# A change to a kernel

A Trainium2 kernel in raw Bass. Each change is traced through the code before it is run; then its result is given, and at the end why.

## The inputs

From the reference program:

~~~python
D_MODEL = 1024
BATCH = 1
SEQ = 512
DEPTH = 2
GRID_W = 64
CTX_LEN = 256
HEAD_DIM = 64
N_HEADS_TOTAL = D_MODEL // HEAD_DIM
A_HEADS = N_HEADS_TOTAL // 2
A_KV_HEADS = A_HEADS // 4
A_REP = A_HEADS // A_KV_HEADS
B_HEADS = N_HEADS_TOTAL // 4
C_HEADS = N_HEADS_TOTAL // 4
DIFF_DIM = HEAD_DIM // 2
WIN_H_MAX = 8
WIN_W = 16
Q_BLOCK = 128
FFN_DIM = ((8 * D_MODEL // 3 + 127) // 128) * 128
ROPE_THETA = 10000.0
EPS = 1e-6
IN_SIZES = (A_HEADS * HEAD_DIM, A_KV_HEADS * HEAD_DIM, A_KV_HEADS * HEAD_DIM,
            B_HEADS * HEAD_DIM, B_HEADS * HEAD_DIM, B_HEADS * HEAD_DIM,
            C_HEADS * HEAD_DIM, C_HEADS * HEAD_DIM, C_HEADS * HEAD_DIM)
IN_COLS = A_HEADS * HEAD_DIM + 2 * A_KV_HEADS * HEAD_DIM + 3 * B_HEADS * HEAD_DIM + 3 * C_HEADS * HEAD_DIM
CHUNK = 64
QBLOCK = 128
MIX_WIDTH = D_MODEL
CONV_WIDTH = MIX_WIDTH // 4
CONV_K = 3
ATT_WIDTH = (MIX_WIDTH - CONV_WIDTH) // 2
DSA_HEADS = ATT_WIDTH // HEAD_DIM
ROPE_DIM = HEAD_DIM // 4
def setup_inputs(seed=0):
    out = dict(first_inputs(seed))
    for name, value in second_inputs(seed + 1).items():
        if name != "x":
            out[name + "_2"] = value
    return out
def setup_inputs(seed=0):
    import zlib
    import numpy as np
    out = dict(_drawn_inputs(seed))
    spreads = {}
    factors = {'b_ada': 3.048,
     'g_norm1': 8.0,
     'gq_a': 8.0,
     'gk_a': 8.0,
     'gq_b': 8.0,
     'gk_b': 8.0,
     'rpb_b': 8.0,
     'gq_c': 8.0,
     'gk_c': 8.0,
     'lambda_q1': 8.0,
     'lambda_k1': 8.0,
     'lambda_q2': 8.0,
     'lambda_k2': 6.825,
     'g_subln': 21.672,
     'g_norm2': 8.0,
     'conv_b': 8.0,
     'rel_bias_2': 3.241}
    for name, (base, spread) in spreads.items():
        noise = np.random.default_rng([zlib.crc32(name.encode()), seed]).standard_normal(out[name].shape)
        drawn = base * np.exp(spread * noise) if base else spread * noise
        out[name] = __import__('jax').numpy.asarray(drawn.astype(out[name].dtype))
    for name, factor in factors.items():
        out[name] = (out[name] * factor).astype(out[name].dtype)
    return out
~~~

## The kernel

This version passes the check below. Parts that the changes do not touch are left out, as marked.

~~~python
import math
from contextlib import ExitStack
import numpy as np
import concourse.bass as bass
from concourse import mybir
F32 = mybir.dt.float32
F32R = mybir.dt.float32r
I32 = mybir.dt.int32
ALU = mybir.AluOpType
ACT = mybir.ActivationFunctionType
AX = mybir.AxisListType
P = 128
D = 1024
KT = D // P
SEQ = 512
# ... lines 16 to 33 left out
NRAW = 3
NSPLIT = 3
AHEAD = 2
# ... lines 37 to 74 left out
def param_columns():
    cols, n = {}, 0
    for name, rows in (("b_ada", 2 * 48), ("g_norm1", 16), ("g_norm2", 16), ("conv_w", 2 * 3 * 2 * FT),
                       ("conv_b", 2 * 2 * FT), ("conv_w_2", 2 * 3 * 2), ("ln1_g_2", 16), ("ln1_b_2", 16),
                       ("ln2_g_2", 16), ("ln2_b_2", 16), ("ln3_g_2", 16), ("ln3_b_2", 16), ("c", 8),
                       ("c_ctx", 8), ("gains", 14)):
        cols[name] = (n, rows)
# ... lines 82 to 86 left out
def weight_chunks():
    chunks, ids = [], {}
    def add(key, name, layer, k0, nk, pieces):
        ids.setdefault(key, []).append(len(chunks))
        chunks.append((name, layer, k0, nk, pieces))
# ... lines 92 to 99 stand in the diff
                add(("qkv", s, l), "w_in", l, 0, KT, tile["pieces"])
        for s in streams(l):
# ... lines 102 to 105 left out
        for s in streams(l):
            for step in ffn_steps(GROUPS_1, 2):
                if step[0] == "up":
                    _, g, j, part = step
                    add(("ffn", s, l), "w_up", l, 0, KT, cols(part * FFN + (GROUPS_1[g][0] + j) * P))
                else:
                    _, g, n = step
                    add(("ffn", s, l), "w_down", l, GROUPS_1[g][0], GROUPS_1[g][1], cols(n * P))
    for l in range(DEPTH):
# ... lines 115 to 124 left out
        for step in ffn_steps(GROUPS_2, 1):
            if step[0] == "up":
                _, g, j, _ = step
                add(("ff", l), "w_ff1_2", l, 0, KT, cols((GROUPS_2[g][0] + j) * P))
            else:
# ... lines 130 to 142 stand in the diff
GROUPS_1 = [(0, 8), (8, 8), (16, 6)]
GROUPS_2 = [(0, 8), (8, 8), (16, 8), (24, 8)]
def ffn_steps(groups, parts):
    steps = []
# ... lines 147 to 168 left out
        tiles.append(dict(kind="v", col=n * P, pieces=[(0, P, c)]))
# ... lines 170 to 175 left out
def aux_before(tiles, j):
    before = [m for m in range(j) if m % 2 == j % 2 and ("blk" in tiles[m] or is_value(tiles[m]))]
    return before[-1] if before else None
def mixer_tiles():
    t = [dict(kind="qk", slot=4 + m, rope=2, scale=1.0, pieces=[(0, P, 1280 + P * m)]) for m in range(2)]
    t.append(dict(kind="qk", slot=6, rope=2, scale=1.0, pieces=[(32 * j, 32, 1536) for j in range(4)]))
    t.append(dict(kind="dv", pieces=[(0, 64, 1216), (64, 64, 1568)]))
    t += [dict(kind="qk", slot=m, rope=0, scale=0.125, pieces=[(0, P, 768 + P * m)]) for m in range(3)]
    t.append(dict(kind="qk", slot=3, rope=0, scale=1.0, pieces=[(0, 64, 1152), (64, 64, 1152)]))
    t += [dict(kind="plain", slot=13 + m, scale=1.0, pieces=[(0, P, P * m)]) for m in range(6)]
    t += [dict(kind="plain", slot=7 + m, scale=0.125, pieces=[(0, P, 1576 + P * m)]) for m in range(3)]
    t += [dict(kind="plain", slot=10 + m, scale=1.0, pieces=[(0, P, 1960 + P * m)]) for m in range(3)]
# ... lines 188 to 198 stand in the diff
    return [n for n in (2 * (step - INDEX_FIRST), 2 * (step - INDEX_FIRST) + 1) if 0 <= n < len(INDEX_STEPS)]
def index_rounds(step):
# ... lines 201 to 205 left out
def build(nc, A, out, counts):
# ... lines 207 to 212 left out
    def mark(name, key, by=1):
        totals[name] = totals.get(name, 0) + by
        assert (name, key) not in marked, (name, key)
        marked.add((name, key))
        counts[name, key] = totals[name]
        return sems[name], by
    def at(name, key):
        if strict:
            return sems[name], counts[name, key]
        return sems[name], counts.get((name, key), 1)
    marked = set()
    strict = bool(counts)
    with ctx:
        def sb(name, shape, dt=F32, where=ctx):
            return where.enter_context(nc.sbuf_tensor(name, shape, dt))
# ... lines 228 to 231 left out
        RAW = sb("w_raw", [P, NRAW, KT, P])
        WH = sb("w_hi", [P, NSPLIT, KT, P], F32R)
        WL = sb("w_lo", [P, NSPLIT, KT, P], F32R)
        ACC = sb("acc", [P, SEQ])
        RSTD = sb("rstd", [P, SEQ])
        WORK = sb("work", [P, 4 * 768])
        PACK = sb("const_sb", [P, 8 * P + 64 + 2])
        PRM = sb("params", [P, NGRP, P])
# ... lines 240 to 245 stand in the diff
        EPSC = sb("eps_cols", [P, 4])
        NMAX = sb("neg_max", [P, 4])
# ... lines 248 to 252 left out
        PS = ctx.enter_context(nc.psum_tensor("psum", [P, 8, 512], F32))
        IDENT, MEAN, BLK64, BLK32, PAIR, HALF_D, HALF_I, CAUSAL = (PACK[:, i * P:(i + 1) * P] for i in range(8))
        WINDOW = PACK[:, 8 * P:8 * P + 64]
        FREQ = PACK[:, 8 * P + 64:8 * P + 66]
        BLK = (BLK64, BLK32)
# ... lines 258 to 263 stand in the diff
        def prm_range(name, i, n):
            c = PCOL[name][0] + i
            return PRM[:, :, :].rearrange("p g c -> p (g c)")[:, c:c + n]
        ph = ExitStack()
# ... lines 268 to 270 left out
        WA = sb("w_ada_first", [P, 4, KT, 4 * P], where=ph)
        LAMV = ACC[:, P:3 * P].rearrange("p (l a d) -> p l a d", l=2, a=4)
        ph.close()
        ph = ExitStack()
        QK = sb("qk_t", [P, 13, SEQ + CTX], where=ph)
        VN = sb("v_nat", [P, 6, 640], where=ph)
# ... lines 277 to 282 stand in the diff
        GL = sb("hid_lo", [P, 2, 8, SEQ], F32R, where=ph)
        MU = sb("mid_u", [P, 3, SEQ], where=ph)
        MG = sb("mid_g", [P, 3, SEQ], where=ph)
        ph.close()
        ph = ExitStack()
# ... lines 288 to 299 left out
        ph = ExitStack()
# ... lines 301 to 307 left out
        ph = ExitStack()
# ... lines 309 to 312 left out
        for i in range(NRAW):
            sem(f"w_loaded{i}")
# ... lines 315 to 321 stand in the diff
                     "group_turned", "pt_copied_act", "pt_copied_dve", "pv_done", "o_step", "o_squared", "sub_sum",
                     "sub_std", "o_hi", "o_lo", "resid", "mid_ready", "conv_step", "silu_ready", "prod_ready", "hid_hi",
                     "hid_lo", "down_done", "trig_step", "trig_act", "idx_done", "idx_relu", "idx_step",
# ... lines 325 to 330 stand in the diff
                w = A["w_ada"][0, :, i * 4 * P:(i + 1) * 4 * P].rearrange("(k p) n -> p k n", p=P)
# ... lines 332 to 338 stand in the diff
                    for half in range(2):
                        sp.dma_start(RAW[64 * half:64 * half + 64, c % NRAW, 0:4, :],
                                     w[256 * half:256 * half + 256, :].rearrange("(k p) n -> p k n", p=64)).then_inc(
                                         *mark(f"w_loaded{c % NRAW}", (c, half), 16))
# ... lines 343 to 348 stand in the diff
                    sp.dma_start(RAW[:, c % NRAW, 0:nk, dst:dst + width], w).then_inc(
# ... lines 350 to 358 stand in the diff
            k0 = 0 if stream == "x" else SEQ
            vt = range(6) if stream == "x" else range(4, 6)
            steps, turns, groups = [], [], []
            def columns(t):
                return slice(k0 + t * P, k0 + (t + 1) * P)
            def rows(r, n, slot_q, slot_k, t):
                return [(QK[r:r + n, slot_q, columns(t)], QK[r:r + n, slot_k, k0:k0 + nk])]
            def values(col):
                return [[VN[:, j, col + 64 * lane:col + 64 * lane + 64] for j in vt] for lane in range(2)]
# ... lines 368 to 392 left out
        def attention_plan_2(layer):
            steps, turns, groups = [], [], []
# ... lines 395 to 416 left out
        def attention_plan_3(layer):
            steps, turns, groups = [], [], []
            for t in range(4):
                qc = slice(t * P, (t + 1) * P)
                for pair in range(2):
# ... lines 422 to 425 left out
                    turns.append(dict(parts=[(len(steps) - 1, 0), (len(steps) - 1, 1)], v=v, t=t, group=len(groups)))
# ... lines 427 to 433 stand in the diff
                u["after"] = u["parts"][-1][0]
# ... lines 435 to 454 left out
            banks = 0
            for i in range(len(steps) + 4):
# ... lines 457 to 461 left out
                if q is not None:
# ... lines 463 to 465 left out
                    for n, a in enumerate(range(0, len(chunks), 4)):
                        u["fills"].append((banks, a, chunks[a:a + 4], ("pt_copied_act", "pt_copied_dve")[n % 2]))
                        banks += 1
                o = att["ends"].get(i - 1)
# ... lines 470 to 475 stand in the diff
                    att["users"][b] = who
            for g in groups:
# ... lines 478 to 483 stand in the diff
            if i == j:
# ... lines 485 to 490 left out
        def turn_bank(b):
            return 4 + b % 2
        def att_out(att, o, H):
            k = att["groups"][o]["tile"]
# ... lines 495 to 498 left out
        def att_scaled(att):
            if att["S"][0] == "att3":
                return ACC[:, :].rearrange("p (k c) -> p k c", c=P)
            return ACC[:, 0:att["nt"] * P]
        def out_bank(att, o):
# ... lines 504 to 515 stand in the diff
            stage = [0]
            def stage_end():
# ... lines 518 to 520 left out
            def product(out_ap, lhs, rhs, nk):
                for k in range(nk):
                    for n, (a, b) in enumerate(((0, 0), (0, 1), (1, 0))):
                        m = pe.matmul(out_ap, lhs(a, k), rhs(b, k), start=(k == 0 and n == 0),
# ... lines 525 to 531 stand in the diff
                w = weights(c)
                product(out_ap, lambda a, k: w[a][:, k, :], lambda b, k: acts[b][:, k, 0:T], nk).then_inc(
                    *mark("w_used", c))
            H = (HH, HL)
            def turn_in(S, n):
                for i in range(n):
                    for half in range(2):
                        b = (2 * i + half) % 8
                        if 2 * i + half >= 8:
                            pe.wait_ge(*at("turned_taken", (S, 2 * i + half - 8)))
# ... lines 542 to 544 left out
                        m.then_inc(*mark("turned", (S, 2 * i + half)))
# ... lines 546 to 552 left out
                    pe.wait_ge(*at("v_copied" if is_value(tiles[p]) else "blk_std", (S, p)))
            def turn_values(S, j, T):
# ... lines 555 to 567 stand in the diff
                    beside(i - 1)
                    if i < n:
# ... lines 570 to 600 left out
                        pe.wait_ge(*at("resid", (S, n - 4)))
                    tile_t(cs[n], PS[:, lin_bank(n), 0:T], H, T)
# ... lines 603 to 608 stand in the diff
                for i in range(len(steps) + 4):
                    if i < len(steps):
# ... lines 611 to 613 left out
                        for lo in range(0, st["nk"], 512):
                            hi = min(lo + 512, st["nk"])
# ... lines 616 to 622 left out
                    if o is not None and groups[o]["diff"] is not None:
                        b = groups[o]["bank"]
                        pe.wait_ge(*at("o_squared", (S, o)))
                        bank_free(b)
# ... lines 627 to 633 stand in the diff
                            bank_free(b)
                            for n, (lane, kt) in enumerate(chunks):
# ... lines 636 to 640 left out
                                src = att["prob"][steps[j]["slots"][part]]
# ... lines 642 to 646 left out
                    if q is not None:
# ... lines 648 to 651 left out
                        before = o - 1 if att["one_out"] else o - 2
                        if u["first"] and before >= 0:
                            pe.wait_ge(*at("o_step", (S, before, "scaled")))
# ... lines 655 to 662 left out
                        else:
                            for e in range(4):
                                for kt in range(nkt):
                                    m = pe.matmul(PS[:, out_bank(att, o), e * P:(e + 1) * P], u["v"][e][kt],
# ... lines 667 to 672 stand in the diff
                    if o is not None:
                        b = groups[o]["recip_bank"]
                        bank_free(b)
                        for u in turns:
# ... lines 677 to 684 left out
                            else:
                                for lane in range(2):
# ... lines 687 to 692 stand in the diff
                for n, step in enumerate(ffn_steps(groups, parts)):
                    if step[0] == "up":
# ... lines 695 to 701 left out
                    else:
                        _, g, m = step
# ... lines 704 to 719 left out
            for g in range(NGRP):
                m = pe.transpose(PS[:, 6 + g // 4, (g % 4) * P:(g % 4 + 1) * P], PROWS[:, g, :], IDENT)
            m.then_inc(*mark("turned", "params"))
# ... lines 723 to 736 stand in the diff
                for s in ("c", "x"):
                    stat(("n1", s, l), TOKENS[s])
# ... lines 739 to 806 left out
        def _(act):
            stage = [0]
            def stage_end():
                stage[0] += 1
# ... lines 811 to 825 stand in the diff
                         "conv_w": A["conv_w"].rearrange("l t (r p) -> (l t r) p", p=P),
                         "conv_b": A["conv_b"].rearrange("l (r p) -> (l r) p", p=P),
# ... lines 828 to 865 left out
            def project(S, tiles, cs, T, dst, off, beside=lambda i: None):
                n = len(tiles)
                for i in range(n + 1):
                    beside(i - 1)
                    if i < n:
                        split_ahead(cs[i])
                        t = tiles[i]
                        ps = PS[:, lin_bank(i), 0:T]
# ... lines 874 to 877 left out
                                act.wait_ge(*at("v_turned" if is_value(tiles[p]) else "blk_done", (S, p)))
# ... lines 879 to 895 left out
            def attend(att):
                S, steps, turns, groups, PTt = att["S"], att["steps"], att["turns"], att["groups"], att["PT"]
                prob = att["prob"]
                w = att["nt"] * P
                def copy_turned(q, fills):
                    for b, a, chunks, who in fills:
                        if who == "pt_copied_act":
                            act.wait_ge(*at("group_turned", (S, b)))
                            if q >= 2:
                                act.wait_ge(*at("pv_done", (S, q - 2)))
# ... lines 906 to 912 stand in the diff
                    if i < len(steps):
                        st = steps[i]
                        for lane in range(2):
                            act.wait_ge(*at("neg_max", (S, i, lane)))
                            if st["free"][lane] is not None:
# ... lines 918 to 920 left out
                                else:
                                    act.wait_ge(*at("group_turned", (S, turns[j]["fills"][-1][0])))
# ... lines 923 to 956 left out
            def ffn(S, cs, T, l, groups, parts):
# ... lines 958 to 964 left out
                def silu(q):
# ... lines 966 to 1007 left out
            def layer_norm(S, cs=None):
# ... lines 1009 to 1023 left out
                for k in range(KT):
# ... lines 1025 to 1028 left out
                    nc.scalar.activation(HH[:, k, :], XT[:, k, :], ACT.Copy).then_inc(*mark("h_hi", (S, k)))
                stage_end()
            act.dma_start(PACK[:, :], A["const_pack"]).then_inc(*mark("consts_in", "pack", 16))
            for i, name in enumerate(("lambda_q1", "lambda_k1", "lambda_q2", "lambda_k2")):
                for l in range(DEPTH):
                    act.dma_start(LAMV[:, l, i, :], A[name][l:l + 1, :].broadcast_to([P, 32])).then_inc(
# ... lines 1035 to 1038 left out
            for i in range(6):
                src = A["x"][0, i * P:(i + 1) * P, :] if i < 4 else A["ctx"][0, (i - 4) * P:(i - 3) * P, :]
                act.dma_start(XN[:, i, :], src).then_inc(*mark("acts_in", "last" if i == 5 else i, 16))
            act.wait_ge(*at("zeroed", "rel"))
            act.dma_start(RPB_PAD, RPBR[:, :].unsqueeze(1).broadcast_to([120, 64, P])).then_inc(
                *mark("pad_written", "rpb", 16))
            act.dma_start(REL_PAD, RELR[:, :].unsqueeze(1).broadcast_to([12, P, 384])).then_inc(
                *mark("pad_written", "last", 16))
            act.wait_ge(*at("turned_taken", "params"))
# ... lines 1048 to 1057 stand in the diff
                    act.dma_start(ROPE[:, i, :], A["const_rope"][:, i, :]).then_inc(
                        *mark("tab_in", ("rope", l) if i == 3 else (l, i), 16))
                act.wait_ge(*at("pad_written", "last"))
                for part in range(2):
                    for h in range(B_HEADS):
                        row = (l * B_HEADS + h) * 15 + 1 - part
                        act.dma_start(TB[64 * part:64 * part + 64, h, :, :],
                                      bass.AP(RPB_PAD.tensor, row * 64 * P + 63, [[P - 1, 64], [64 * P, 14], [1, 64]])
                                      ).then_inc(*mark("tab_in", ("win", l) if (part, h) == (1, 3) else (l, part, "w", h), 16))
                for s in ("c", "x"):
                    norm(("n1", s, l), XT if s == "x" else CT, TOKENS[s],
                         lambda k: MOD[:, l, k, int(s == "c"):int(s == "c") + 1])
                    project(("qkv", s, l), qkv_tiles(s, l), IDS["qkv", s, l], TOKENS[s], QK, SEQ if s == "c" else 0)
# ... lines 1071 to 1078 stand in the diff
                for s in streams(l):
                    norm(("n2", s, l), XT if s == "x" else CT, TOKENS[s],
# ... lines 1081 to 1083 left out
            for i in range(2):
                act.dma_start(XN[:, i, :], A["mem_2"][0, i * P:(i + 1) * P, :]).then_inc(
                    *mark("mem_in", "last" if i else 0, 16))
            for k in range(KT):
                nc.scalar.activation(HH[:, k, :], XT[:, k, :], ACT.Copy).then_inc(*mark("h_hi", ("x", k)))
            stage_end()
            for l in range(DEPTH):
                if l == 0:
                    act.dma_start(POSI[:, :], A["positions_2"][0:1, :].broadcast_to([P, SEQ])).then_inc(
                        *mark("tab_in", ("pos", l), 16))
                for h in range(6):
                    act.dma_start(TBK[:, h, :], bass.AP(REL_PAD.tensor, (l * 6 + h) * P * 384 + 127, [[383, P], [1, 256]])
                                  ).then_inc(*mark("bias2_in", (l, h), 16))
# ... lines 1097 to 1155 left out
        def _(dve):
# ... lines 1157 to 1161 left out
            def own(name, key, ins):
                ins.then_inc(*mark(name, key))
                dve.wait_ge(*at(name, key))
            def lo(name, key, out_ap, full, hi):
                nc.vector.tensor_tensor(out_ap, full, hi.bitcast(F32), ALU.subtract).then_inc(*mark(name, key))
# ... lines 1167 to 1235 left out
            def residual(S, n, c, ps, k, T, x, gate, scale, prev=None, mean=None):
# ... lines 1237 to 1244 left out
                if mean is not None and k:
                    key = (mean, "mean"), "total" if k == KT - 1 else k
# ... lines 1247 to 1253 left out
            def attend(att):
                S, steps, turns, groups, PTt = att["S"], att["steps"], att["turns"], att["groups"], att["PT"]
                prob = att["prob"]
                w = att["nt"] * P
                for i in range(len(steps) + 5):
                    if i < len(steps):
                        st = steps[i]
                        for lane in range(2):
                            ps = scores(att, i, lane)
                            dve.wait_ge(*at("scores_done", (S, i, lane)))
                            for n, (a, b, bias) in enumerate(st["adds"][lane]):
                                if bias.shape[1] == 1:
                                    ins = nc.vector.tensor_scalar(ps[:, a:b], ps[:, a:b], bias, None, ALU.add)
                                else:
                                    ins = nc.vector.tensor_tensor(ps[:, a:b], ps[:, a:b], bias, ALU.add)
                                own("bias_step", (S, i, lane, n), ins)
                            c = (2 * i + lane) % 4
                            nc.vector.tensor_reduce(NMAX[:, c:c + 1], ps[:, 0:st["nk"]], AX.X, ALU.max,
                                                    negate=True).then_inc(*mark("neg_max", (S, i, lane)))
# ... lines 1273 to 1300 left out
                    if o is not None:
# ... lines 1302 to 1306 left out
                        if S[0] == "att3":
                            r = RSTD[:, 0:2 * P].rearrange("p (a c) -> p a c", a=2).unsqueeze(2).broadcast_to([P, 2, 2, P])
                            ins = nc.vector.tensor_tensor(ACC[:, :].rearrange("p (a b c) -> p a b c", a=2, b=2),
                                                          PS[:, out_bank(att, o), :].rearrange("p (a b c) -> p a b c", a=2, b=2),
                                                          r, ALU.mult)
                        else:
                            ins = nc.vector.tensor_tensor(ACC[:, 0:w], PS[:, out_bank(att, o), 0:w], RSTD[:, 0:w], ALU.mult)
# ... lines 1314 to 1321 left out
                    o = att["ends"].get(i - 4)
                    if o is not None and groups[o]["diff"] is not None:
# ... lines 1324 to 1329 stand in the diff
                def product(q):
                    if parts == 2:
# ... lines 1332 to 1345 left out
                for n, step in enumerate(ffn_steps(groups, parts)):
                    if step[0] == "down":
                        _, g, k = step
# ... lines 1349 to 1353 left out
                    if parts == 2:
                        i = l * 6 * FT + part * FT + q
                        m = (MU, MG)[part]
                        ps = PS[:, lin_bank(up), 0:T]
# ... lines 1358 to 1379 left out
            def layer_norm(S):
# ... lines 1381 to 1387 left out
                for k in range(KT + 1):
                    if k < KT:
                        if k >= 2:
                            dve.wait_ge(*at("x_ready", (S, k - 2)))
# ... lines 1392 to 1397 left out
            nc.vector.memset(PROWS[:, NGRP - 1, :], 0.0).then_inc(*mark("zeroed", "prows"))
            nc.vector.memset(RPBR[:, :], 0.0).then_inc(*mark("zeroed", "rpb"))
            nc.vector.memset(RELR[:, :], 0.0).then_inc(*mark("zeroed", "rows"))
            nc.vector.memset(EPSC[:, 0:1], EPS).then_inc(*mark("zeroed", "eps"))
            nc.vector.memset(EPSC[:, 1:2], LN_EPS).then_inc(*mark("zeroed", "ln_eps"))
            dve.wait_ge(*at("bias_in", "last"))
            nc.vector.tensor_scalar(RELR[:, 0:127], RELR[:, 0:127], RELR[:, 127:128], None, ALU.add).then_inc(
                *mark("zeroed", "rel"))
            dve.wait_ge(*at("turned", "params"))
            nc.vector.tensor_copy(PRM[:, 0:4, :], PS[:, 6, :].rearrange("p (g c) -> p g c", c=P)).then_inc(
                *mark("param_step", "prm"))
            nc.vector.tensor_copy(PRM[:, 4:NGRP, :], PS[:, 7, 0:(NGRP - 4) * P].rearrange("p (g c) -> p g c", c=P)).then_inc(
# ... lines 1410 to 1415 stand in the diff
            prod = ACC[:, 0:128].rearrange("p (l a d) -> p l a d", l=2, a=2)
            for l in range(DEPTH):
                v = LAMV[:, l, :, :].rearrange("p (a b) d -> p a b d", b=2)
                own("param_step", ("lam_prod", l), nc.vector.tensor_tensor(prod[:, l], v[:, :, 0, :], v[:, :, 1, :], ALU.mult))
                nc.vector.tensor_reduce(LAM[:, l, 2:4], prod[:, l], AX.X, ALU.add).then_inc(
                    *mark("param_step", "lam_sum" if l else ("lam_sum", l)))
            dve.wait_ge(*at("param_act", "lam_exp"))
            for l in range(DEPTH):
                lam_init = 0.8 - 0.6 * math.exp(-0.3 * l)
                own("param_step", ("lam_diff", l), nc.vector.tensor_tensor(LAM[:, l, 3:4], LAM[:, l, 1:2], LAM[:, l, 0:1],
                                                                          ALU.subtract))
                own("param_step", ("neg_lam", l), nc.vector.tensor_scalar(LAM[:, l, 2:3], LAM[:, l, 3:4], -lam_init, None,
# ... lines 1428 to 1438 stand in the diff
                    for s in range(2):
                        nc.vector.scalar_tensor_tensor(GMOD[:, l, w, s, :], MOD[:, l, 8 + 24 * w:16 + 24 * w, s], 1.0,
# ... lines 1441 to 1448 stand in the diff
                    si = int(s == "c")
# ... lines 1450 to 1452 left out
                    if si:
                        dve.wait_ge(*at("tab_in", ("win", l)))
                        for h in range(B_HEADS):
                            nc.vector.tensor_tensor(TB[:, h], TB[:, h], WINDOW.unsqueeze(1).broadcast_to([P, 14, 64]),
                                                    ALU.add).then_inc(*mark("bias_step", ("window", l, h)))
                    t0 = 4 if si else 0
                    nt = TOKENS[s] // P
# ... lines 1460 to 1462 left out
                for s in streams(l):
# ... lines 1464 to 1474 stand in the diff
                    stage_end()
# ... lines 1476 to 1488 left out
            for l in range(DEPTH):
# ... lines 1490 to 1517 left out
                def beside(step):
# ... lines 1519 to 1524 left out
                    for n in index_logits(step):
# ... lines 1526 to 1532 left out
                        else:
                            ins = nc.vector.scalar_tensor_tensor(sc, TMP[n % 2][:, 0:nk], w, sc, ALU.mult, ALU.add)
# ... lines 1535 to 1610 left out
~~~

## The check

Each version is built for the chip and then run in the instruction-level simulator with its race detector on. The run must end, and the outputs must be finite and agree with the reference within bounds. A version can fail by a data race, a semaphore race, a deadlock, NaN or inf, wrong values, a read of memory that it has not written, or a refusal by the build. The simulator fills memory that was never written with NaN and refuses most reads of bytes that still belong to an earlier tile.

## Change 1, to the kernel above

~~~diff
--- before.py
+++ after.py
@@ -92,8 +92,8 @@
     def cols(c):
         return [(0, P, c)]
     def ada(key, step):
-        for l, n in ada_beside(key, step):
-            add(("ada", l, n), "w_ada", l, 0, KT, cols(n * P))
+        for l, b, j in ada_beside(key, step):
+            add(("ada", l, b, j), "w_ada", l, 2 * j, 2, [(0, 4 * P, 4 * P * b)])
     for l in range(DEPTH):
         for s in ("c", "x"):
             for tile in qkv_tiles(s, l):
@@ -130,13 +130,16 @@
                 _, g, n = step
                 add(("ff", l), "w_ff2_2", l, GROUPS_2[g][0], GROUPS_2[g][1], cols(n * P))
     return chunks, ids
-ADA_FIRST = 16
+ADA_FIRST = 4
 def ada_beside(key, step):
-    if key == ("att", "c", 0) and step < ADA_FIRST:
-        return [(1, step)]
-    if key[0] == "att" and key[1] == "x" and step < 48 - ADA_FIRST:
-        return [(key[2], ADA_FIRST + step)]
-    return []
+    if key[0] != "att" or key[1] != "x":
+        return []
+    l = key[2]
+    parts = [(l, b, j) for b in range(ADA_FIRST, 12) for j in range(4)]
+    if l == 0:
+        parts += [(1, b, j) for b in range(ADA_FIRST) for j in range(4)]
+        return parts[2 * step:2 * step + 2] if step < 8 else parts[step + 8:step + 9]
+    return parts[step:step + 1]
 def streams(layer):
     return ("x", "c")[:DEPTH - layer]
 TOKENS = {"x": SEQ, "c": CTX}
@@ -188,11 +191,6 @@
     t += [dict(kind="v", col=m * P, pieces=[(0, P, 2344 + P * m)]) for m in range(3)]
     return t
 CHUNKS, IDS = weight_chunks()
-def is_split(c):
-    return CHUNKS[c][0] != "w_ada"
-SPLITS = [c for c in range(len(CHUNKS)) if is_split(c)]
-RANK = {c: r for r, c in enumerate(SPLITS)}
-AFTER_ADA = [c for s, l in (("x", 0), ("c", 0), ("x", 1)) for c in IDS["out", s, l][:AHEAD]]
 INDEX_STEPS = [(t, h) for t in (3, 2, 1) for h in range(8)]
 INDEX_FIRST, CONV_STEP = 5, 17
 def index_logits(step):
@@ -240,6 +238,8 @@
         MOD = sb("mod", [P, DEPTH, 48, 2])
         GMOD = sb("gain_mod", [P, DEPTH, 2, 2, KT])
         SILU = sb("silu_c", [P, KT, 2])
+        SILUS = sb("silu_split", [P, KT, 4], F32R)
+        SEL = sb("sum_split", [4, 2])
         HG = sb("head_gain", [P, 2, len(GAINS)])
         LAM = sb("lam", [P, 2, 4])
         RELC = sb("rel_const", [P, 12])
@@ -258,6 +258,7 @@
         SQ = [WORK[:, 512 * i:512 * i + 512] for i in range(2)]
         TMP = [WORK[:, 1024 + 512 * i:1536 + 512 * i] for i in range(2)]
         PROBS = {width: [WORK[:, width * i:width * (i + 1)] for i in range(4 * 768 // width)] for width in (512, 768)}
+        TMP_ROWS = [WORK[0:4, 512 * b:512 * b + 512] for b in range(ADA_FIRST)]
         def prm(name, i):
             c = PCOL[name][0] + i
             return PRM[:, c // P, c % P:c % P + 1]
@@ -277,6 +278,7 @@
         TB = sb("win_bias", [P, B_HEADS, 14, GRID_W], where=ph)
         ROPE = sb("rope_1", [P, 4, SEQ], where=ph)
         PT = sb("probs_t", [P, 2, 12 * P], where=ph)
+        AROW = sb("ada_rows", [4, 4 * P], where=ph)
         ph.close()
         ph = ExitStack()
         GH = sb("hid_hi", [P, 2, 8, SEQ], F32R, where=ph)
@@ -315,7 +317,7 @@
         for i in range(4):
             sem(f"ada_in{i}")
         for name in ("w_hi", "w_lo", "w_used", "stage_end", "consts_in", "rows_in", "acts_in", "mem_in", "bias_in",
-                     "tab_in", "bias2_in", "pad_written", "zeroed", "x_ready", "ada_ready", "v_turned", "mem_hi_made", "mem_lo_made", "turned", "turned_taken", "param_step", "param_act",
+                     "tab_in", "bias2_in", "pad_written", "zeroed", "x_ready", "ada_ready", "first_hi", "first_lo", "first_used", "ada_rows", "ada_turned", "ada_taken", "v_turned", "mem_hi_made", "mem_lo_made", "turned", "turned_taken", "param_step", "param_act",
                      "ada_done", "sq_ready", "sum_step", "stat_done", "std_ready", "norm_step", "norm_mid", "h_hi", "h_lo",
                      "lin_done", "raw_copied", "raw_squared", "v_copied", "blk_done", "blk_std", "qk_step",
                      "rot_done", "rope_step", "scores_done", "bias_step", "neg_max", "exp_done", "mix_step", "sum_recip", "recip_turned", "recip_copied",
@@ -325,6 +327,8 @@
                      "cv_step", "cv_hi", "out_turned", "out_copied", "out_stored"):
             sem(name)
         block = ctx.enter_context(nc.Block())
+        def wide(slot):
+            return slot.rearrange("p k c -> p (k c)").rearrange("p (k n) -> p k n", n=4 * P)
         @block.sync
         def _(sp):
             for i in range(4):
@@ -332,7 +336,7 @@
                 sp.dma_start(WA[:, i, :, :], w).then_inc(*mark(f"ada_in{i}", "first", 16))
             for c, (name, layer, k0, nk, pieces) in enumerate(CHUNKS):
                 if c >= NRAW:
-                    sp.wait_ge(*at("w_lo" if is_split(c - NRAW) else "w_used", c - NRAW))
+                    sp.wait_ge(*at("w_lo", c - NRAW))
                 if name == "w_out":
                     src = pieces[0][2]
                     w = A[name][layer, :, src:src + P]
@@ -343,6 +347,11 @@
                     sp.dma_start(RAW[:, c % NRAW, 4:KT, :], w[512:D, :].rearrange("(k p) n -> p k n", p=P)).then_inc(
                         *mark(f"w_loaded{c % NRAW}", c, 16))
                     continue
+                if name == "w_ada":
+                    src = pieces[0][2]
+                    w = A[name][layer, k0 * P:(k0 + nk) * P, src:src + 4 * P].rearrange("(k p) n -> p k n", p=P)
+                    sp.dma_start(wide(RAW[:, c % NRAW]), w).then_inc(*mark(f"w_loaded{c % NRAW}", c, 16))
+                    continue
                 for n, (dst, width, src) in enumerate(pieces):
                     w = A[name][layer, k0 * P:(k0 + nk) * P, src:src + width].rearrange("(k p) n -> p k n", p=P)
                     key = c if n == len(pieces) - 1 else (c, n)
@@ -350,9 +359,8 @@
                         *mark(f"w_loaded{c % NRAW}", key, 16))
         def lin_bank(i):
             return i % 4
-        def ada_out(l, n):
-            a = n - ADA_FIRST if n >= ADA_FIRST else n
-            return PS[:, 7, 2 * a:2 * a + 2]
+        def ada_last(S, i):
+            return [(l, b) for l, b, j in ada_beside(S, i) if j == 3] if i >= 0 else []
         def attention_plan_1(stream, layer):
             nt = TOKENS[stream] // P
             nk = SEQ + CTX if stream == "x" else CTX
@@ -427,7 +435,7 @@
                     groups.append(dict(tile=4 * pair, diff=None))
             return finish_plan(("att3", layer), steps, turns, groups, PT3, 1)
         def finish_plan(S, steps, turns, groups, PTt, nt):
-            att = dict(one_out=bool(ada_beside(S, 0)), S=S, steps=steps, turns=turns, groups=groups, PT=PTt, nt=nt)
+            att = dict(one_out=bool(ada_beside(S, 0)), ada_bank={}, S=S, steps=steps, turns=turns, groups=groups, PT=PTt, nt=nt)
             att["wide"] = any(st["nk"] > 512 for st in steps)
             att["prob"] = PROBS[768 if att["wide"] else 512]
             for q, u in enumerate(turns):
@@ -470,6 +478,9 @@
                 if o is not None:
                     groups[o]["recip_bank"] = banks
                     banks += 1
+                for block in ada_last(S, i - 1):
+                    att["ada_bank"][block] = banks
+                    banks += 1
             att["users"] = {}
             for u in turns:
                 for b, _, _, who in u["fills"]:
@@ -478,6 +489,8 @@
                 att["users"][g["recip_bank"]] = "recip_copied"
                 if g["diff"] is not None:
                     att["users"][g["bank"]] = "sub_std"
+            for b in att["ada_bank"].values():
+                att["users"][b] = "ada_taken"
             return att
         def recip_columns(att, u):
             (i, a), (j, _) = u["parts"]
@@ -504,12 +517,11 @@
             return 6 if att["one_out"] else 6 + o % 2
         @block.gpsimd
         def _(pool):
-            for c, (_, _, _, nk, _) in enumerate(CHUNKS):
-                if not is_split(c):
-                    continue
+            for c, (name, _, _, nk, _) in enumerate(CHUNKS):
+                nk = KT if name == "w_ada" else nk
                 pool.wait_ge(*at("w_hi", c))
-                nc.gpsimd.tensor_tensor(WL[:, RANK[c] % NSPLIT, 0:nk, :], RAW[:, c % NRAW, 0:nk, :],
-                                        WH[:, RANK[c] % NSPLIT, 0:nk, :].bitcast(F32), ALU.subtract).then_inc(
+                nc.gpsimd.tensor_tensor(WL[:, c % NSPLIT, 0:nk, :], RAW[:, c % NRAW, 0:nk, :],
+                                        WH[:, c % NSPLIT, 0:nk, :].bitcast(F32), ALU.subtract).then_inc(
                                             *mark("w_lo", c))
         @block.tensor
         def _(pe):
@@ -525,7 +537,7 @@
                                       stop=(k == nk - 1 and n == 2))
                 return m
             def weights(c):
-                w = (WH[:, RANK[c] % NSPLIT], WL[:, RANK[c] % NSPLIT])
+                w = (WH[:, c % NSPLIT], WL[:, c % NSPLIT])
                 pe.wait_ge(*at("w_lo", c))
                 return w
             def tile_t(c, out_ap, acts, T, nk=KT):
@@ -555,13 +567,25 @@
                 for t in range(T // P):
                     m = pe.transpose(PS[:, 4 + j % 2, t * P:(t + 1) * P], SQ[j % 2][:, t * P:(t + 1) * P], IDENT)
                 m.then_inc(*mark("v_turned", (S, j)))
-            def ada(key, step):
-                for l, n in ada_beside(key, step):
-                    c, = IDS["ada", l, n]
-                    pe.wait_ge(*at(f"w_loaded{c % NRAW}", c))
-                    for k in range(KT):
-                        m = pe.matmul(ada_out(l, n), RAW[:, c % NRAW, k, :], SILU[:, k, :], start=k == 0, stop=k == KT - 1)
-                    m.then_inc(*mark("w_used", c))
+            def ada_product(out_ap, hi, lo, j):
+                for k in range(2):
+                    for n, w in enumerate((hi, lo)):
+                        m = pe.matmul(out_ap, SILUS[:, 2 * j + k, :], w[:, k, :], start=(j == 0 and k == 0 and n == 0),
+                                      stop=(j == 3 and k == 1 and n == 1))
+                return m
+            def ada(S, i, before):
+                for l, b, j in ada_beside(S, i):
+                    c, = IDS["ada", l, b, j]
+                    hi, lo = weights(c)
+                    if j == 0 and before:
+                        pe.wait_ge(*at("ada_rows", before[-1]))
+                    ada_product(PS[0:4, 7, :], wide(hi), wide(lo), j).then_inc(*mark("w_used", c))
+                    if j == 3:
+                        before.append((l, b))
+            def ada_turn(rows, out):
+                for n in range(4):
+                    m = pe.matmul(out(n), rows[:, n * P:(n + 1) * P], SEL[:, :], start=True, stop=True)
+                return m
             def project(S, tiles, cs, T, rots, beside=lambda i: None):
                 n = len(tiles)
                 for i in range(n + 2):
@@ -603,6 +627,7 @@
             def attend(att):
                 S, steps, turns, groups, PTt = att["S"], att["steps"], att["turns"], att["groups"], att["PT"]
                 depth = 1 if att["wide"] else 2
+                ada_rows = []
                 def bank_free(b):
                     if b >= 2:
                         pe.wait_ge(*at(att["users"][b - 2], (S, b - 2)))
@@ -627,7 +652,6 @@
                         w = att["nt"] * P
                         pe.matmul(PS[:, turn_bank(b), 0:w], BLK64, RSTD[:, 0:w], start=True, stop=True).then_inc(
                             *mark("sub_sum", (S, o)))
-                    ada(S, i)
                     turned = turns[att["after"][i - 1]] if i - 1 in att["after"] else None
                     def turn(fills):
                         for b, a, chunks, _ in fills:
@@ -667,6 +691,7 @@
                                                   PTt[:, q % 2, (e // 2 * nkt + kt) * P:(e // 2 * nkt + kt + 1) * P],
                                                   start=kt == 0, stop=kt == nkt - 1)
                         m.then_inc(*mark("pv_done", (S, q)))
+                    ada(S, i, ada_rows)
                     if turned is not None:
                         turn(turned["fills"][2:])
                     o = att["ends"].get(i - 1)
@@ -687,6 +712,11 @@
                                     m = pe.matmul(PS[64 * lane:64 * lane + 64, turn_bank(b), u["t"] * P:(u["t"] + 1) * P],
                                                   r[:, lane:lane + 1].broadcast_to([P, 64]), IDENT, start=True, stop=True)
                         m.then_inc(*mark("recip_turned", (S, o)))
+                    for block in ada_last(S, i - 1):
+                        b = att["ada_bank"][block]
+                        pe.wait_ge(*at("ada_rows", block))
+                        bank_free(b)
+                        ada_turn(AROW, lambda n: PS[:, turn_bank(b), 2 * n:2 * n + 2]).then_inc(*mark("ada_turned", block))
             def ffn(S, cs, T, groups, parts):
                 up = 0
                 down = 0
@@ -723,14 +753,16 @@
             pe.wait_ge(*at("acts_in", "last"))
             pe.wait_ge(*at("turned_taken", "params"))
             turn_in("in", 6)
-            pe.wait_ge(*at("param_act", "silu"))
             pe.wait_ge(*at("turned_taken", ("in", 7)))
-            for n in range(ADA_FIRST):
-                if n % 4 == 0:
-                    pe.wait_ge(*at(f"ada_in{n // 4}", "first"))
-                for k in range(KT):
-                    m = pe.matmul(ada_out(0, n), WA[:, n // 4, k, n % 4 * P:(n % 4 + 1) * P], SILU[:, k, :],
-                                  start=k == 0, stop=k == KT - 1)
+            pe.wait_ge(*at("param_step", "silu_lo"))
+            for n in range(4 * ADA_FIRST):
+                pe.wait_ge(*at("first_lo", n))
+                ada_product(PS[0:4, 4 + n // 4, :], wide(WH[:, n % NSPLIT]), wide(WL[:, n % NSPLIT]), n % 4).then_inc(
+                    *mark("first_used", n))
+            pe.wait_ge(*at("turned_taken", ("in", 8)))
+            for b in range(ADA_FIRST):
+                pe.wait_ge(*at("ada_rows", (0, b)))
+                m = ada_turn(TMP_ROWS[b], lambda n: PS[:, 0, 8 * b + 2 * n:8 * b + 2 * n + 2])
             m.then_inc(*mark("ada_ready", "first"))
             stage_end()
             for l in range(DEPTH):
@@ -811,15 +843,15 @@
                 act.drain().then_inc(*mark("stage_end", ("act", stage[0])))
                 act.wait_ge(sems["stage_end"], 3 * stage[0])
             def split(c):
-                nk = CHUNKS[c][3]
+                nk = KT if CHUNKS[c][0] == "w_ada" else CHUNKS[c][3]
                 act.wait_ge(*at(f"w_loaded{c % NRAW}", c))
-                if RANK[c] >= NSPLIT:
-                    act.wait_ge(*at("w_used", SPLITS[RANK[c] - NSPLIT]))
-                nc.scalar.activation(WH[:, RANK[c] % NSPLIT, 0:nk, :], RAW[:, c % NRAW, 0:nk, :], ACT.Copy).then_inc(
+                if c >= NSPLIT:
+                    act.wait_ge(*at("w_used", c - NSPLIT))
+                nc.scalar.activation(WH[:, c % NSPLIT, 0:nk, :], RAW[:, c % NRAW, 0:nk, :], ACT.Copy).then_inc(
                     *mark("w_hi", c))
             def split_ahead(c):
-                if RANK[c] + AHEAD < len(SPLITS) and SPLITS[RANK[c] + AHEAD] not in AFTER_ADA:
-                    split(SPLITS[RANK[c] + AHEAD])
+                if c + AHEAD < len(CHUNKS):
+                    split(c + AHEAD)
             def rows_in():
                 act.wait_ge(*at("zeroed", "rows"))
                 views = {"b_ada": A["b_ada"].rearrange("l (r p) -> (l r) p", p=P),
@@ -906,7 +938,16 @@
                             n = len(chunks) * P
                             nc.scalar.activation(PTt[:, q % 2, a * P:a * P + n], PS[:, turn_bank(b), 0:n],
                                                  ACT.Copy).then_inc(*mark("pt_copied_act", (S, b)))
+                ada_rows = []
                 for i in range(len(steps) + 5):
+                    for block in ada_last(S, i - 1):
+                        act.wait_ge(*at("w_used", IDS["ada", block[0], block[1], 3][0]))
+                        if ada_rows:
+                            act.wait_ge(*at("ada_turned", ada_rows[-1]))
+                        nc.scalar.activation(AROW[:, :], PS[0:4, 7, :], ACT.Copy).then_inc(*mark("ada_rows", block))
+                        ada_rows.append(block)
+                    for l, b, j in ada_beside(S, i):
+                        split_ahead(IDS["ada", l, b, j][0])
                     q = att["after"].get(i - 1)
                     if q is not None:
                         copy_turned(q, turns[q]["fills"][:1])
@@ -1048,10 +1089,22 @@
             c0 = PCOL["c"][0] % P
             silu_in = PRM[:, PCOL["c"][0] // P, c0:c0 + 16].rearrange("p (s k) -> p k s", s=2)
             nc.scalar.activation(SILU[:, :, :], silu_in, ACT.Silu).then_inc(*mark("param_act", "silu"))
+            act.wait_ge(*at("param_act", "silu"))
+            nc.scalar.activation(SILUS[:, :, 0:2], SILU[:, :, :], ACT.Copy).then_inc(*mark("param_act", "silu_hi"))
+            for n in range(4 * ADA_FIRST):
+                if n % 4 == 0:
+                    act.wait_ge(*at(f"ada_in{n // 4}", "first"))
+                if n >= NSPLIT:
+                    act.wait_ge(*at("first_used", n - NSPLIT))
+                nc.scalar.activation(wide(WH[:, n % NSPLIT]), WA[:, n // 4, n % 4 * 2:n % 4 * 2 + 2, :], ACT.Copy).then_inc(
+                    *mark("first_hi", n))
+            for b in range(ADA_FIRST):
+                act.wait_ge(*at("first_used", 4 * b + 3))
+                nc.scalar.activation(TMP_ROWS[b], PS[0:4, 4 + b, :], ACT.Copy).then_inc(*mark("ada_rows", (0, b)))
             act.wait_ge(*at("param_step", "lam_sum"))
             nc.scalar.activation(LAM[:, :, 0:2], LAM[:, :, 2:4], ACT.Exp).then_inc(*mark("param_act", "lam_exp"))
             for c in range(AHEAD):
-                split(SPLITS[c])
+                split(c)
             stage_end()
             for l in range(DEPTH):
                 for i in range(4):
@@ -1071,8 +1124,6 @@
                     stage_end()
                 for s in streams(l):
                     attend(attention_plan_1(s, l))
-                    for c in IDS["out", s, l][:AHEAD]:
-                        split(c)
                     stage_end()
                     out_proj(IDS["out", s, l])
                     stage_end()
@@ -1324,6 +1375,10 @@
                         dve.wait_ge(*at("o_hi", (S, o)))
                         k = groups[o]["tile"]
                         lo("o_lo", (S, o), HL[:, k, 0:w], ACC[:, 0:w], HH[:, k, 0:w])
+                    for block in ada_last(S, i - 1):
+                        b = att["ada_bank"][block]
+                        dve.wait_ge(*at("ada_turned", block))
+                        own("ada_taken", (S, b), take_mod(block[0], 4 * block[1], 4 * block[1] + 4, PS[:, turn_bank(b), 0:8]))
             def ffn(S, cs, T, l, groups, parts, x, gate, mean=None):
                 total = sum(n for _, n in groups)
                 place = [(g, j) for g, (_, n) in enumerate(groups) for j in range(n)]
@@ -1410,6 +1465,7 @@
                 *mark("turned_taken", "params"))
             dve.wait_ge(*at("turned_taken", "params"))
             dve.wait_ge(*at("param_step", "prm"))
+            own("param_step", "sel", nc.vector.tensor_tensor(SEL[:, :], IDENT[0:4, 0:2], IDENT[0:4, 2:4], ALU.add))
             for i, scale in enumerate((0.125, 1.0, 0.125, 1.0, 32.0 ** -0.5, 1.0)):
                 src = prm_range("gains", 0, 2 * len(GAINS)).rearrange("p (l i) -> p l i", i=len(GAINS))[:, :, i]
                 nc.vector.tensor_scalar(HG[:, :, i], src, scale, None, ALU.mult).then_inc(*mark("param_step", ("hg", i)))
@@ -1428,11 +1484,11 @@
                                                                          ALU.add))
                 nc.vector.tensor_scalar(HG[:, l, 6:7], prm("gains", l * len(GAINS) + 6), 1.0 - lam_init, None, ALU.mult).then_inc(
                     *mark("param_step", ("g_sub", l)))
-            def take_mod(l, a, b):
-                ps = PS[:, 7, 0:2 * (b - a)].rearrange("p (n s) -> p n s", s=2)
-                own("param_step", ("mod", l, a), nc.vector.tensor_tensor(
-                    MOD[:, l, a:b, :], ps, prm_range("b_ada", l * 48 + a, b - a).unsqueeze(2).broadcast_to([P, b - a, 2]),
-                    ALU.add))
+            def take_mod(l, a, b, ps):
+                return nc.vector.tensor_tensor(
+                    MOD[:, l, a:b, :], ps.rearrange("p (n s) -> p n s", s=2),
+                    prm_range("b_ada", l * 48 + a, b - a).unsqueeze(2).broadcast_to([P, b - a, 2]), ALU.add)
+            def gain_mod(l, a, b):
                 for w, name in enumerate(("g_norm1", "g_norm2")):
                     if not a <= 8 + 24 * w < b:
                         continue
@@ -1441,8 +1497,14 @@
                                                        prm_range(name, l * KT, KT), ALU.add, ALU.mult).then_inc(
                                                            *mark("param_step", ("gmod", l, w, s)))
             turn_in("in", 6, lambda i: (XT, i) if i < 4 else (CT, i - 4))
+            dve.wait_ge(*at("param_act", "silu_hi"))
+            lo("param_step", "silu_lo", SILUS[:, :, 2:4], SILU[:, :, :], SILUS[:, :, 0:2])
+            for n in range(4 * ADA_FIRST):
+                dve.wait_ge(*at("first_hi", n))
+                lo("first_lo", n, wide(WL[:, n % NSPLIT]), WA[:, n // 4, n % 4 * 2:n % 4 * 2 + 2, :], wide(WH[:, n % NSPLIT]))
             dve.wait_ge(*at("ada_ready", "first"))
-            take_mod(0, 0, ADA_FIRST)
+            own("param_step", ("mod", 0), take_mod(0, 0, 4 * ADA_FIRST, PS[:, 0, 0:8 * ADA_FIRST]))
+            gain_mod(0, 0, 4 * ADA_FIRST)
             stage_end()
             for l in range(DEPTH):
                 for s in ("c", "x"):
@@ -1464,11 +1526,9 @@
                     si = int(s == "c")
                     attend(attention_plan_1(s, l))
                     if s == "x":
-                        dve.wait_ge(*at("w_used", IDS["ada", l, 47][0]))
-                        take_mod(l, ADA_FIRST, 48)
-                    else:
-                        dve.wait_ge(*at("w_used", IDS["ada", 1, ADA_FIRST - 1][0]))
-                        take_mod(1, 0, ADA_FIRST)
+                        gain_mod(l, 4 * ADA_FIRST, 48)
+                        if l == 0:
+                            gain_mod(1, 0, 4 * ADA_FIRST)
                     stage_end()
                     out_proj(("out", s, l), IDS["out", s, l], TOKENS[s], CT if si else XT,
                              lambda k: MOD[:, l, 16 + k, si:si + 1])
~~~

### Trace

1. The hunks in order.
   - `ada_beside` and `weight_chunks`: ada chunks become two k-tiles by 512 columns, keyed `(l, b, j)`. `ADA_FIRST` is 4 blocks.
   - `is_split`, `SPLITS`, `RANK`, `AFTER_ADA` go; slots become `c % NSPLIT`.
   - New tensors: `SILUS` [P,8,4] F32R, `SEL` [4,2], `AROW` [4,512]. `TMP_ROWS` aliases `WORK[0:4]`.
   - New semaphores: `first_hi`, `first_lo`, `first_used`, `ada_rows`, `ada_turned`, `ada_taken`.
   - sync: every RAW slot waits `w_lo`; ada DMAs go through `wide`.
   - `finish_plan`: `ada_bank` numbers join the turn banks 4 and 5.
   - gpsimd: low parts for all chunks.
   - tensor: `ada_product` into `PS[0:4, 7, :]`, `ada_turn`; the opening uses banks 4 to 7 and then bank 0.
   - scalar: `split`, `split_ahead`, AROW copies, an opening loop of 16 `first_hi`, four TMP_ROWS copies.
   - vector: `SEL`, `silu_lo`, 16 `first_lo`; `take_mod` gets a PSUM argument and `gain_mod` is split from it.

2. Chunk counts. Layer 0 has 8·4 + 16 = 48 parts. Steps 0 to 7 take two each (parts 0 to 15), step 8 takes `parts[16:17]`, and step 39 takes part 47. Layer 1 has 32 parts in steps 0 to 31. Are there 40 steps in the x attention? The plan's step loops are left out, so this count rests on unseen lines.

3. Shapes of a chunk. A RAW slot holds 8·128 = 1024 elements per partition; `wide` views it as [2, 512]. The DMA source is two k-tiles by 512 columns, so it matches. `nk = KT` in `split` and on gpsimd covers all 1024 elements. One 16-increment per chunk lands on `w_loaded{c % 3}`, and slot reuse waits `w_lo` of `c - 3`, which itself follows the `w_hi` read.

4. The arithmetic. `SILUS` columns are hi0, hi1, lo0, lo1, so a product has 4 rows and 512 fp32 columns, exactly one bank. `start` is set once per block (j = 0, k = 0, hi), and 16 matmuls accumulate. `SEL` is `IDENT[0:4, 0:2] + IDENT[0:4, 2:4]`, a one at r = s and r = s + 2, so `ada_turn` adds the hi and lo rows. In `ada_turn` each `start=True` clears bits, not data, by the Trainium skill's PSUM page, so the earlier column pairs survive.

5. Bank 7 during attention. `one_out` is true whenever `ada_beside(S, 0)` is non-empty, and `out_bank` then stays on 6. Block reuse of bank 7 waits `ada_rows` of the block before. AROW reuse waits `ada_turned`. Turn banks are numbered sub, fills, recip, ada in the plan, and the tensor queue issues them in that order. `ada_taken` keyed `(S, b)` serves `bank_free`.

6. Splits on double steps. At step i, `split_ahead(c + 1)` waits `w_used` of c, which the tensor queue issues in its own iteration i, after scores and one `pv`. Does that need scalar work of iteration i? The printed copies that `pv` needs come from earlier iterations; the rest of scalar's loop is left out, so nothing more is claimed here.

7. The opening, bank use. `turn_in("in", 6)` makes 12 halves; banks 4 to 7 hold halves 4 to 7 last, and bank 0 holds half 8. The waits on `("in", 7)` and `("in", 8)` protect banks 4 to 7 and bank 0. TMP_ROWS needs 4·512 = 2048 of 3072 columns of WORK.

8. The opening, order on the scalar queue. It runs: `silu` (`param_act` 1), `silu_hi` (2), then `first_hi` for n = 0, 1, 2 without a use wait. At n = 3 comes `act.wait_ge(*at("first_used", n - NSPLIT))`, that is `first_used` for 0. Only after all 16 trips and the four row copies does it reach `act.wait_ge(*at("param_step", "lam_sum"))` and the Exp that marks `("param_act", "lam_exp")`.

9. Who gives `first_used` 0? The tensor queue, after `turned_taken ("in", 7)`, `silu_lo`, and `pe.wait_ge(*at("first_lo", n))` with n = 0. All three of these come from the vector queue: its `turn_in`, its `lo("param_step", "silu_lo", ...)`, and its `lo("first_lo", n, ...)`.

10. Where does vector stand by then? Its order is `SEL`, the `HG` scales, the lambda products, `lam_sum`, and then `dve.wait_ge(*at("param_act", "lam_exp"))`. The lines `lam_diff`, `neg_lam`, the definitions of `take_mod` and `gain_mod`, and only then `turn_in("in", 6, ...)`, `silu_lo` and `first_lo` follow.

11. Can that wait be met early? `at` returns the running total at the mark of `lam_exp`. Scalar's marks of `silu` and `silu_hi` precede it, so the total is at least one beyond what scalar has given when it stops at n = 3. The printed lines show no other engine marking `param_act`, and any such mark made before would be in that total only in addition to its own increment.

12. The ring is therefore closed: scalar at n = 3 waits for tensor's `first_used` 0; tensor waits for vector's `turn_in` and `first_lo` 0; vector waits for scalar's `lam_exp`, which stands behind n = 3 in scalar's in-order stream. Could the three WH slots let scalar pass? They cover n = 0, 1, 2 out of 16. Before the change scalar went from `silu` straight to `lam_sum` and the Exp, with no wait on tensor between, so vector was released.

13. The remaining places, briefly. `gain_mod(0, 0, 16)` reads rows 8 to 15 of MOD, filled by the first `take_mod` under `own`. Later blocks use `own` on `ada_taken` before `gain_mod(l, 16, 48)`, so its rows 32 to 39 are complete.

14. Weighing. The attention part is consistent as far as it is printed. The cycle of step 12 depends on no timing, no hidden length and no data, and it stands at the start of the program, before any output. A hang of scalar, tensor and vector in the opening is forecast, met before any other fault.

Verdict before the run: it deadlocks (chance of passing: 3 in 100).

### Result

The version deadlocked.

~~~text
DeadlockException: Deadlock detected!
simulate(): machine quiescent with 62 timeline(s) still parked — deadlock:
  core 0 I-1378: parked on SemWait { wait: SyncWait { sync_type: semaphore, id: 107, ant_name: Some("w_hi"), wait_mode: sem_ge_imm, wait_value: Some(1), wait_reg: None }, receive_overhead_ns: 35 }
  core 0 I-23343: parked on SemWait { wait: SyncWait { sync_type: semaphore, id: 124, ant_name: Some("first_used"), wait_mode: sem_ge_imm, wait_value: Some(1), wait_reg: None }, receive_overhead_ns: 8 }
[cut]
~~~

## Trying a fix

Step 12 already has this fault. In the message, `first_used` with `wait_value: Some(1)` is scalar's wait at n = 3; `w_hi` with 1 is gpsimd's first wait, downstream of it. The list is cut. A repair must give `lam_exp` before scalar first waits on tensor.

~~~diff
--- before.py
+++ after.py
@@ -1092,4 +1092,6 @@
             act.wait_ge(*at("param_act", "silu"))
             nc.scalar.activation(SILUS[:, :, 0:2], SILU[:, :, :], ACT.Copy).then_inc(*mark("param_act", "silu_hi"))
+            act.wait_ge(*at("param_step", "lam_sum"))
+            nc.scalar.activation(LAM[:, :, 0:2], LAM[:, :, 2:4], ACT.Exp).then_inc(*mark("param_act", "lam_exp"))
             for n in range(4 * ADA_FIRST):
                 if n % 4 == 0:
@@ -1102,6 +1104,4 @@
                 act.wait_ge(*at("first_used", 4 * b + 3))
                 nc.scalar.activation(TMP_ROWS[b], PS[0:4, 4 + b, :], ACT.Copy).then_inc(*mark("ada_rows", (0, b)))
-            act.wait_ge(*at("param_step", "lam_sum"))
-            nc.scalar.activation(LAM[:, :, 0:2], LAM[:, :, 2:4], ACT.Exp).then_inc(*mark("param_act", "lam_exp"))
             for c in range(AHEAD):
                 split(c)
~~~

Vector marks `lam_sum` before it waits for `lam_exp`, so scalar's Exp now needs nothing from the opening products. Vector then reaches `turn_in`, `silu_lo` and `first_lo`, and tensor can give `first_used`. The `param_act` total at `lam_exp` stays 3 and no space is added. The risk is a fault hidden until now, most likely in attention, where `split_ahead` of a double step waits on tensor's same iteration and part of both loops is not printed. Chance of passing: 77 in 100.

The patched version passed the check.

The pass confirms in the simulator that `lam_exp` ahead of the loop opens the ring; it was not run on a chip. The fault is cured: the Exp moves, no wait is dropped. It gives up the overlap of `first_hi` 0 to 2 with vector's lambda sums. The cause's "A repair must give `lam_exp` before scalar first waits on tensor" is too strong: vector's wait for it and its users could instead stand after the `first_lo` loop.

## Why change 1 failed

The deciding rule is in the code: each queue meets its waits in written order, so an increment that stands behind a wait cannot help to satisfy it. Before the change the Exp stood behind no wait on the opening products. A chip would hang too (not run): the Trainium skill's page on hangs names an unsatisfiable set of semaphore waits as a cause.

The trace in hindsight. Steps 8 to 12 decided it, and they hold. Step 7's numbers hold as well: with `b = (2 * i + half) % 8` and 12 halves, halves 8 to 11 go to banks 0 to 3, so banks 4 to 7 do hold 4 to 7 last.

Step 2's forty steps and step 6's order inside scalar's loop rested on left-out lines. The deadlock does not test them; the pass of the patched version, which keeps those lines, speaks for them in the simulator.

To carry over. When a loop that waits on other engines is inserted into an engine's queue, list every increment that this engine gives after the loop, and check that no engine the loop depends on waits for one of them first.
